# Splitting the output-projection weights ahead of time in DRAM scratch, with retimed output-projection jobs and Pool help in the last layer norm

A Trainium2 kernel in Tile, reviewed for correctness before it was run.

## The reference

~~~python
import jax, jax.numpy as jnp
from jax import lax
import numpy as np
D_MODEL = 1024
BATCH = 1
SEQ = 1024
DEPTH = 2
DEC_BATCH = 8
DEC_SEQ = 1
PAST_LEN = 1024
PAGE_SIZE = 128
N_META = 16
N_A = DEPTH // 2
N_B = DEPTH - N_A
POOL_WINDOWS = (2, 4, 8, 16)
N_POOL_GROUPS = len(POOL_WINDOWS)
POOL_GC = D_MODEL // N_POOL_GROUPS
MAX_POOL = max(POOL_WINDOWS)
POOL_STATE = MAX_POOL - 1
HEAD_DIM = 64
N_HEADS = D_MODEL // HEAD_DIM
N_KV_HEADS = 4
GROUP = N_HEADS // N_KV_HEADS
KV_DIM = N_KV_HEADS * HEAD_DIM
WINDOW = 128
BLOCK = 128
ATTN_SCALE = HEAD_DIM ** -0.5
D_FF = 2816
CONV_W = 3
ALPHA = (2.0 * DEPTH) ** 0.25
BETA = (8.0 * DEPTH) ** -0.25
LN_EPS = 1e-5
NEG = -1e30
kernel_name = "yoco_pool_swa_sink_convffn_step"
def layer_norm(x, g, b):
    xf = x.astype(jnp.float32)
    mu = jnp.mean(xf, axis=-1, keepdims=True)
    var = jnp.mean(jnp.square(xf - mu), axis=-1, keepdims=True)
    y = (xf - mu) * lax.rsqrt(var + LN_EPS) * g.astype(jnp.float32) + b.astype(jnp.float32)
    return y.astype(x.dtype)
def pool_mixer(xs, w_pool, scale):
    L = xs.shape[1]
    xf = xs.astype(jnp.float32)
    cs = jnp.pad(jnp.cumsum(xf, axis=1), ((0, 0), (MAX_POOL, 0), (0, 0)))
    t = jnp.arange(L)
    parts = []
    for gi, w in enumerate(POOL_WINDOWS):
        ch = slice(gi * POOL_GC, (gi + 1) * POOL_GC)
        win = cs[:, MAX_POOL:MAX_POOL + L, ch] - cs[:, MAX_POOL - w:MAX_POOL - w + L, ch]
        cnt = jnp.minimum(w, t + 1).astype(jnp.float32)[None, :, None]
        parts.append(win / cnt - xf[..., ch])
    d = jnp.stack(parts, axis=2).astype(xs.dtype)
    y = jnp.einsum('blgc,gce->blge', d, w_pool).reshape(xs.shape)
    return y * scale
def conv_ffn(xs, prefix, w_in, conv_w, conv_b, w_out):
    S = xs.shape[1]
    gu = xs @ w_in
    g, u = gu[..., :D_FF], gu[..., D_FF:]
    gp = jnp.concatenate([prefix.astype(g.dtype), g], axis=1)
    c = conv_b
    for k in range(CONV_W):
        c = c + gp[:, k:k + S] * conv_w[k]
    h = jax.nn.silu(c) * u
    return h @ w_out, gp[:, -(CONV_W - 1):]
def sink_attention(q, k, v, mask, sinks):
    s = jnp.einsum('...qkgd,...skd->...kgqs', q, k).astype(jnp.float32) * ATTN_SCALE
    s = jnp.where(mask, s, NEG)
    sink = sinks.astype(jnp.float32).reshape(N_KV_HEADS, GROUP, 1, 1)
    m = jnp.maximum(jnp.max(s, axis=-1, keepdims=True), sink)
    e = jnp.exp(s - m)
    den = jnp.sum(e, axis=-1, keepdims=True) + jnp.exp(sink - m)
    p = (e / den).astype(v.dtype)
    return jnp.einsum('...kgqs,...skd->...qkgd', p, v)
def band_blocks(t, pad):
    B = t.shape[0]
    t = jnp.pad(t, ((0, 0), (pad, 0), (0, 0), (0, 0)))
    nb = t.shape[1] // BLOCK
    t = t.reshape(B, nb, BLOCK, N_KV_HEADS, HEAD_DIM)
    prev = jnp.pad(t[:, :-1], ((0, 0), (1, 0), (0, 0), (0, 0), (0, 0)))
    return jnp.concatenate([prev, t], axis=2)
def band_mask(nb, pad):
    n = jnp.arange(nb)[:, None, None]
    i = jnp.arange(BLOCK)[None, :, None]
    j = jnp.arange(2 * BLOCK)[None, None, :]
    qp = n * BLOCK + i
    kp = (n - 1) * BLOCK + j
    return (kp <= qp) & (qp - kp < WINDOW) & (kp >= pad)
def swa_prompt(x, k_band, v_band, mask, pad, w_q, b_q, sinks, w_o, b_o):
    B, L, _ = x.shape
    q = (x @ w_q + b_q).reshape(B, L, N_KV_HEADS, GROUP, HEAD_DIM)
    q = jnp.pad(q, ((0, 0), (pad, 0), (0, 0), (0, 0), (0, 0)))
    Lp = L + pad
    q = q.reshape(B, Lp // BLOCK, BLOCK, N_KV_HEADS, GROUP, HEAD_DIM)
    o = sink_attention(q, k_band, v_band, mask[None, :, None, None], sinks)
    o = o.reshape(B, Lp, N_HEADS * HEAD_DIM)[:, pad:]
    return o @ w_o + b_o
def swa_sample(x, k_all, v_all, mask, w_q, b_q, sinks, w_o, b_o):
    DB, S, _ = x.shape
    q = (x @ w_q + b_q).reshape(DB, S, N_KV_HEADS, GROUP, HEAD_DIM)
    o = sink_attention(q, k_all, v_all, mask[None, None, None], sinks)
    return o.reshape(DB, S, N_HEADS * HEAD_DIM) @ w_o + b_o
def setup_inputs(seed: int = 0) -> dict:
    key = jax.random.key(seed)
    ks = jax.random.split(key, 26)
    nrm = jax.random.normal
    f32 = jnp.float32
    kv_col_scale = jnp.concatenate([jnp.ones((KV_DIM,), f32), jnp.full((KV_DIM,), BETA, f32)])
    return {
        "x_prompt": nrm(ks[0], (BATCH, SEQ, D_MODEL), f32),
        "x_sample": nrm(ks[1], (DEC_BATCH, DEC_SEQ, D_MODEL), f32),
        "state_pool": nrm(ks[2], (N_A, DEC_BATCH, POOL_STATE, D_MODEL), f32),
        "state_conv": nrm(ks[3], (DEPTH, DEC_BATCH, CONV_W - 1, D_FF), f32),
        "state_k_win": nrm(ks[4], (DEC_BATCH, WINDOW, N_KV_HEADS, HEAD_DIM), f32),
        "state_v_win": nrm(ks[5], (DEC_BATCH, WINDOW, N_KV_HEADS, HEAD_DIM), f32),
        "meta_tokens": nrm(ks[6], (N_META, D_MODEL), f32),
        "pool_w": nrm(ks[7], (N_A, N_POOL_GROUPS, POOL_GC, POOL_GC), f32) * (POOL_GC ** -0.5) * BETA,
        "pool_scale": 1.0 + 0.1 * nrm(ks[8], (N_A, D_MODEL), f32),
        "w_kv": nrm(ks[9], (D_MODEL, 2 * KV_DIM), f32) * (D_MODEL ** -0.5) * kv_col_scale,
        "b_kv": 0.02 * nrm(ks[10], (2 * KV_DIM,), f32),
        "attn_w_q": nrm(ks[11], (N_B, D_MODEL, N_HEADS * HEAD_DIM), f32) * (D_MODEL ** -0.5),
        "attn_b_q": 0.02 * nrm(ks[12], (N_B, N_HEADS * HEAD_DIM), f32),
        "attn_sinks": 0.5 * nrm(ks[13], (N_B, N_HEADS), f32),
        "attn_w_o": nrm(ks[14], (N_B, N_HEADS * HEAD_DIM, D_MODEL), f32) * ((N_HEADS * HEAD_DIM) ** -0.5) * BETA,
        "attn_b_o": 0.02 * nrm(ks[15], (N_B, D_MODEL), f32),
        "ffn_w_in": nrm(ks[16], (DEPTH, D_MODEL, 2 * D_FF), f32) * (D_MODEL ** -0.5),
        "ffn_conv_w": nrm(ks[17], (DEPTH, CONV_W, D_FF), f32) * (CONV_W ** -0.5),
        "ffn_conv_b": 0.02 * nrm(ks[18], (DEPTH, D_FF), f32),
        "ffn_w_out": nrm(ks[19], (DEPTH, D_FF, D_MODEL), f32) * (D_FF ** -0.5) * BETA,
        "ln_mix_g": 1.0 + 0.05 * nrm(ks[20], (DEPTH, D_MODEL), f32),
        "ln_mix_b": 0.02 * nrm(ks[21], (DEPTH, D_MODEL), f32),
        "ln_ffn_g": 1.0 + 0.05 * nrm(ks[22], (DEPTH, D_MODEL), f32),
        "ln_ffn_b": 0.02 * nrm(ks[23], (DEPTH, D_MODEL), f32),
    }
def reference(x_prompt, x_sample, state_pool, state_conv, state_k_win, state_v_win,
              meta_tokens, pool_w, pool_scale, w_kv, b_kv,
              attn_w_q, attn_b_q, attn_sinks, attn_w_o, attn_b_o,
              ffn_w_in, ffn_conv_w, ffn_conv_b, ffn_w_out,
              ln_mix_g, ln_mix_b, ln_ffn_g, ln_ffn_b):
    B = x_prompt.shape[0]
    S = x_sample.shape[1]
    meta = jnp.broadcast_to(meta_tokens[None].astype(x_prompt.dtype), (B, N_META, D_MODEL))
    hp = jnp.concatenate([meta, x_prompt], axis=1)
    hs = x_sample
    L = hp.shape[1]
    pad = (-N_META) % BLOCK
    nb = (L + pad) // BLOCK
    new_pool_p, new_pool_s, new_conv_p, new_conv_s = [], [], [], []
    for layer in range(DEPTH):
        if layer < N_A:
            a = layer
            mix_p = pool_mixer(hp, pool_w[a], pool_scale[a])
            ps = jnp.concatenate([state_pool[a].astype(hs.dtype), hs], axis=1)
            mix_s = pool_mixer(ps, pool_w[a], pool_scale[a])[:, -S:]
            new_pool_p.append(hp[:, -POOL_STATE:])
            new_pool_s.append(ps[:, -POOL_STATE:])
        else:
            bi = layer - N_A
            mix_p = swa_prompt(hp, k_band, v_band, mask_p, pad, attn_w_q[bi], attn_b_q[bi],
                               attn_sinks[bi], attn_w_o[bi], attn_b_o[bi])
            mix_s = swa_sample(hs, k_all, v_all, mask_s, attn_w_q[bi], attn_b_q[bi],
                               attn_sinks[bi], attn_w_o[bi], attn_b_o[bi])
        hp = layer_norm(ALPHA * hp + mix_p, ln_mix_g[layer], ln_mix_b[layer])
        hs = layer_norm(ALPHA * hs + mix_s, ln_mix_g[layer], ln_mix_b[layer])
        zero_prefix = jnp.zeros((B, CONV_W - 1, D_FF), hp.dtype)
        f_p, c_p = conv_ffn(hp, zero_prefix, ffn_w_in[layer], ffn_conv_w[layer], ffn_conv_b[layer], ffn_w_out[layer])
        f_s, c_s = conv_ffn(hs, state_conv[layer], ffn_w_in[layer], ffn_conv_w[layer], ffn_conv_b[layer], ffn_w_out[layer])
        new_conv_p.append(c_p)
        new_conv_s.append(c_s)
        hp = layer_norm(ALPHA * hp + f_p, ln_ffn_g[layer], ln_ffn_b[layer])
        hs = layer_norm(ALPHA * hs + f_s, ln_ffn_g[layer], ln_ffn_b[layer])
        if layer == N_A - 1:
            kv_p = (hp @ w_kv + b_kv).reshape(B, L, 2, N_KV_HEADS, HEAD_DIM)
            k_p, v_p = kv_p[:, :, 0], kv_p[:, :, 1]
            new_k_p = k_p[:, -WINDOW:]
            new_v_p = v_p[:, -WINDOW:]
            k_band = band_blocks(k_p, pad)
            v_band = band_blocks(v_p, pad)
            mask_p = band_mask(nb, pad)
            kv_s = (hs @ w_kv + b_kv).reshape(hs.shape[0], S, 2, N_KV_HEADS, HEAD_DIM)
            k_all = jnp.concatenate([state_k_win.astype(hs.dtype), kv_s[:, :, 0]], axis=1)
            v_all = jnp.concatenate([state_v_win.astype(hs.dtype), kv_s[:, :, 1]], axis=1)
            new_k_s = k_all[:, -WINDOW:]
            new_v_s = v_all[:, -WINDOW:]
            qpos = jnp.arange(S)[:, None]
            kpos = (jnp.arange(WINDOW + S) - WINDOW)[None, :]
            mask_s = (kpos <= qpos) & (qpos - kpos < WINDOW)
    y_prompt = hp[:, N_META:]
    y_sample = hs
    return (y_prompt, y_sample,
            jnp.stack(new_pool_p), jnp.stack(new_pool_s),
            jnp.stack(new_conv_p), jnp.stack(new_conv_s),
            new_k_p, new_v_p, new_k_s, new_v_s)
_drawn_inputs = setup_inputs
def setup_inputs(seed=0):
    import zlib
    import numpy as np
    out = dict(_drawn_inputs(seed))
    spreads = {}
    factors = {'meta_tokens': 4.21,
     'attn_b_q': 64.0,
     'attn_sinks': 41.341,
     'attn_b_o': 3.982,
     'ffn_conv_b': 8.0}
    for name, (base, spread) in spreads.items():
        noise = np.random.default_rng([zlib.crc32(name.encode()), seed]).standard_normal(out[name].shape)
        drawn = base * np.exp(spread * noise) if base else spread * noise
        out[name] = __import__('jax').numpy.asarray(drawn.astype(out[name].dtype))
    for name, factor in factors.items():
        out[name] = (out[name] * factor).astype(out[name].dtype)
    return out
~~~

## The kernel before

This version passed the check below.

Parts that the change does not touch are left out, as marked.

~~~python
from contextlib import ExitStack, nullcontext
import concourse.bass as bass
import concourse.tile as tile
from concourse import mybir
from concourse._compat import with_exitstack
F32 = mybir.dt.float32
F32R = mybir.dt.float32r
AF = mybir.ActivationFunctionType
ALU = mybir.AluOpType
AX = mybir.AxisListType
P = 128
D = 1024
KT = D // P
SEQ = 1024
NMETA = 16
NS = 8
DFF = 2816
NF = DFF // P
ALPHA = 2.0 ** 0.5
EPS = 1e-5
NEG = -1e30
WINDOWS = (2, 4, 8, 16)
HALO = 16
CH = (2, 3, 3)
NCH = len(CH)
BLK0 = [sum(CH[:i]) for i in range(NCH)]
WP = [n * P for n in CH]
LEAD = [NMETA + NS] + [0] * (NCH - 1)
WX = [WP[i] + LEAD[i] for i in range(NCH)]
MOFF = NMETA - 2
NV = NS + 2
C_PSC = 0
C_LN = C_PSC + 8
C_CV = C_LN + 64
C_BQ = C_CV + 2 * 4 * NF
C_BK = C_BQ + 8
C_BO = C_BK + 2
NCOL = C_BO + 8
C_XS = 0
C_IC = C_XS + 8 * NS
C_SP = C_IC + 4 * NMETA
NCOL0 = C_SP + 4 * NS * 3
def r32(ap):
    return ap.bitcast(F32)
@with_exitstack
def trunk_kernel(ctx: ExitStack, tc: tile.TileContext, ins: dict, outs: dict):
    nc = tc.nc
    pool = ctx.enter_context(tc.tile_pool(name="sb", bufs=1))
    psum = ctx.enter_context(tc.tile_pool(name="ps", bufs=1, space=bass.MemoryType.PSUM))
    def bank(name, tag="mm"):
        return psum.tile([P, 512], F32, tag=tag, bufs=6 if tag == "mm" else 2, name=name)
    def tmp(shape, name, dt=F32):
        return pool.tile(shape, dt, tag="tmp", bufs=8, name=name)
    def ltmp(shape, name, dt=F32):
        return pool.tile(shape, dt, tag="lt", bufs=5, name=name)
    def tiny(shape, name):
        return pool.tile(shape, F32, tag="tiny", bufs=6, name=name)
    def hslot(shape, name, dt=F32R):
        return pool.tile(shape, dt, tag="h", bufs=12, name=name)
    cols = pool.tile([P, NCOL], F32, name="cols")
    ident = pool.tile([P, P], F32, name="ident")
    mask = pool.tile([P, 2, 256], F32, name="mask")
    nsink = pool.tile([P, 16], F32, name="nsink")
    sinkv = pool.tile([P, 2], F32, name="sinkv")
    ones = pool.tile([P, P], F32R, name="ones")
    epsc = pool.tile([P, 1], F32, name="epsc")
    cr = pool.tile([P, NF, NCH, 2], F32, name="carry")
    gs = pool.tile([P, NF, NS], F32, name="gs")
    pre = pool.tile([P, NF, NS], F32, name="pre")
    kb0 = pool.tile([P, 2, NMETA + NS], F32, name="kb0")
    q32 = pool.tile([P, 8, NV], F32, name="q32")
    def xh_tile(c, m, name, dt=F32R):
        return pool.tile([P, WX[c]], dt, tag=f"xh{c}_{m}", name=f"{name}{c}_{m}")
    xh = [[xh_tile(c, m, "xh") for m in range(KT)] for c in range(NCH)]
    xl = [pool.tile([P, KT, WX[c]], F32R, name=f"xl{c}") for c in range(NCH)]
    def col(i):
        return cols[:, i:i + 1]
    def load_w(src, name, tag="w", pieces=1, w=None):
        raw = pool.tile([P, 1024], F32, tag="raw", bufs=2, name=f"raw_{name}")
        nc.sync.dma_start(raw, src)
        if w is None:
            w = pool.tile([P, 2, 1024], F32R, tag=tag, bufs={"w": 4, "wo": 2}.get(tag, 1), name=f"w_{name}")
        n = 1024 // pieces
        for i in range(pieces):
            s = slice(i * n, (i + 1) * n)
            nc.scalar.copy(w[:, 0, s], raw[:, s])
            nc.gpsimd.tensor_tensor(w[:, 1, s], raw[:, s], r32(w[:, 0, s]), ALU.subtract)
        return w
    halves = tc.dram_tile([4, P, 2, 1024], F32, name="halves")
    def split_ahead():
        srcs = [ins["wk"][i] for i in range(2)] + [ins["wv"][:, 1024 * i:1024 * (i + 1)] for i in range(2)]
        for i, src in enumerate(srcs):
            for a, e in ((0, 384), (384, 768), (768, 1024)):
                lo = ltmp([P, e - a], f"sl{i}_{a}", F32R)
                nc.sync.dma_start(r32(lo), src[:, a:e])
                hi = ltmp([P, e - a], f"sh{i}_{a}", F32R)
                nc.scalar.copy(hi, r32(lo))
                nc.gpsimd.tensor_tensor(lo, r32(lo), r32(hi), ALU.subtract)
                nc.sync.dma_start(halves[i][:, 0, a:e], r32(hi))
                nc.sync.dma_start(halves[i][:, 1, a:e], r32(lo))
                yield
    def load_halves(i, name):
        w = pool.tile([P, 2, 1024], F32R, tag="w", bufs=4, name=f"w_{name}")
        nc.sync.dma_start(r32(w), halves[i])
        return w
    def mm3(out, wts, movs):
        n = len(wts)
        for k in range(n):
            (wh, wl), (mh, ml) = wts[k], movs[k]
            nc.tensor.matmul(out, lhsT=wh, rhs=mh, start=(k == 0), stop=False)
            nc.tensor.matmul(out, lhsT=wh, rhs=ml, start=False, stop=False)
            nc.tensor.matmul(out, lhsT=wl, rhs=mh, start=False, stop=(k == n - 1))
    def wparts(w, nk=KT):
        return [(w[:, 0, k * P:(k + 1) * P], w[:, 1, k * P:(k + 1) * P]) for k in range(nk)]
    def xparts(c, c0, c1):
        return [(xh[c][k][:, c0:c1], xl[c][:, k, c0:c1]) for k in range(KT)]
    def colsum(parts, W, name, on_pe, own=False, split=False, pairs=False, step=KT):
        ps = bank(f"ps_{name}", "ln")[:, :W]
        if on_pe:
            n = KT // 2 if pairs else KT
            for k in range(n):
                if pairs:
                    t = hslot([P, W], f"pr{k}_{name}", F32)
                    (nc.gpsimd if k < n // 2 else nc.vector).tensor_tensor(t, parts(2 * k), parts(2 * k + 1), ALU.add)
                else:
                    t = parts(k)
                nc.tensor.matmul(ps, lhsT=r32(ones), rhs=t, start=(k == 0), stop=(k == n - 1))
            return ps
        s = [None, None]
        for m in range(0, KT, 2):
            i = m // 2 % 2
            a, b = parts(m), parts(m + 1)
            eng = nc.vector if split and i else nc.gpsimd
            if s[i] is None:
                s[i] = a if own else ltmp([P, W], f"s{i}_{name}")
                eng.tensor_tensor(s[i], a, b, ALU.add)
            else:
                eng.tensor_tensor(s[i], s[i], a, ALU.add)
                eng.tensor_tensor(s[i], s[i], b, ALU.add)
            if (m + 2) % step == 0 and m + 2 < KT:
                yield
        s, s1 = s
        nc.gpsimd.tensor_tensor(s, s, s1, ALU.add)
        sh = ltmp([P, W], f"sh_{name}", F32R)
        sl = ltmp([P, W], f"sl_{name}", F32R)
        nc.scalar.copy(sh, s)
        nc.vector.tensor_tensor(sl, s, r32(sh), ALU.subtract)
        nc.tensor.matmul(ps, lhsT=ones, rhs=sh, start=True, stop=False)
        nc.tensor.matmul(ps, lhsT=ones, rhs=sl, start=False, stop=True)
        return ps
    def exp_tables():
        tc.keep_in_program_order(nc.scalar.preload_act_table_set("natural_log_exp_and_others"))
    marks = []
    def layer_norm(*args, **kw):
        for _ in ln_steps(*args, **kw):
            pass
    def ln_steps(z, W, lni, c, xo, name, out=None, on_pe=False, on_pool=(), lnexp=False, split=False, fin=False):
        again = isinstance(z, list)
        if not again:
            zt, z = z, [z[:, m, :] for m in range(KT)]
        mu = yield from colsum(lambda m: z[m], W, "mu" + name, on_pe, split=split, pairs=fin)
        yield
        def sq(m):
            zm = z[m]
            d = nc.vector.tensor_tensor(zm, zm, mu, ALU.subtract)
            if m == KT - 1:
                marks.append(d.ins)
            t = (hslot if fin else ltmp)([P, W], f"sq_{name}_{m}", F32)
            nc.scalar.activation(t, zm, AF.Square)
            return t
        var = yield from colsum(sq, W, "var" + name, on_pe, own=True, split=split, step=2 if again else KT)
        yield
        rstd = ltmp([P, W], f"rstd_{name}")
        if lnexp:
            nc.scalar.activation(rstd, var, AF.Ln, bias=epsc)
            nc.scalar.activation(rstd, rstd, AF.Exp, scale=-0.5)
        else:
            nc.scalar.activation(rstd, var, AF.Sqrt, bias=epsc)
            nc.vector.reciprocal(rstd, rstd)
        yield
        for m in range(KT):
            g, b = col(C_LN + 16 * lni + m), col(C_LN + 16 * lni + 8 + m)
            zm = z[m]
            y = ltmp([P, W], f"y_{name}_{m}") if again else zm
            if m in on_pool:
                nc.gpsimd.tensor_tensor(y, zm, rstd, ALU.mult)
                zm = y
                if again:
                    xh[c][m] = xh_tile(c, m, "xa")
                if fin:
                    nc.gpsimd.tensor_scalar(zm, zm, g, b, ALU.mult, ALU.add)
                else:
# ... lines 193 to 212 left out
    def acc_tile(c, W, name):
        return pool.tile([P, KT, W], F32, tag=f"acc{c}", name=name)
    def pool_raw(c, g):
        Wr = HALO + WP[c]
        r0 = NMETA + BLK0[c] * P
        raw = pool.tile([P, 2, Wr], F32, tag="wo" if g == 3 else "raw", bufs=2, name=f"praw{c}_{g}")
# ... lines 219 to 221 left out
    raw0 = pool.tile([P, KT, W0], F32, tag="acc1", name="raw0")
# ... lines 223 to 241 left out
    def pool_chunk(c):
        W = WX[c]
# ... lines 244 to 249 left out
        def sums(g):
            raws[g] = raw0[:, 2 * g:2 * g + 2, :] if c == 0 else pool_raw(c, g)
            for kk in range(2):
                k = 2 * g + kk
                mk = hslot if c and g == 3 else tmp
                bufs = [mk([P, HALO + Ws], f"pt{i}_{c}_{k}", F32) for i in range(1 if g == 0 else 2)]
                cur, sh, lo, i = raws[g][:, kk, :], 1, 0, 0
# ... lines 257 to 292 left out
        for g in range(4):
            with tc.issue_after(last[g - 1]) if c == 0 and g else nullcontext():
                if g < 3:
                    sums(g)
# ... lines 297 to 302 left out
    def ffn_pre(L):
        st = pool.tile([P, NF, 2, NS], F32, tag="tmp", bufs=8, name=f"st{L}")
# ... lines 305 to 312 left out
    def ffn(L, first_w):
        gx0 = [0 if L == 0 or c else MOFF for c in range(NCH)]
        ux0 = [0 if L == 0 or c else NMETA for c in range(NCH)]
        lead = [WX[c] - ux0[c] - WP[c] for c in range(NCH)]
        UW = [WX[c] - ux0[c] for c in range(NCH)]
        wg, wu = first_w
        hts, wos, acc = {}, {}, {}
        def ffn1(f, c, wg, wu):
            W, WG, n = UW[c], WX[c] - gx0[c], WP[c]
            pg = bank(f"pg{L}_{f}_{c}")[:, :WG]
            mm3(pg, wparts(wg), xparts(c, gx0[c], WX[c]))
            pu = bank(f"pu{L}_{f}_{c}")[:, :W]
            mm3(pu, wparts(wu), xparts(c, ux0[c], WX[c]))
            w0, w1, w2, b = (col(cvc(L, j, f)) for j in range(4))
            ct = tmp([P, W], f"c{L}_{f}_{c}")
            if c == 0 and L == 0:
                ns = NMETA + n
                g = tmp([P, 2 + ns], f"g{L}_{f}_{c}")
                nc.gpsimd.memset(g[:, 0:2], 0.0)
                nc.scalar.copy(g[:, 2:2 + NMETA], pg[:, :NMETA])
                nc.scalar.copy(gs[:, f, :], pg[:, NMETA:NMETA + NS])
                nc.scalar.copy(g[:, 2 + NMETA:], pg[:, NMETA + NS:])
                t1 = tmp([P, ns], f"t{L}_{f}_{c}")
                nc.gpsimd.tensor_scalar(t1, g[:, 0:ns], w0, b, ALU.mult, ALU.add)
                nc.vector.scalar_tensor_tensor(t1, g[:, 1:1 + ns], w1, t1, ALU.mult, ALU.add)
                nc.vector.scalar_tensor_tensor(ct[:, :NMETA], g[:, 2:2 + NMETA], w2, t1[:, :NMETA], ALU.mult, ALU.add)
                nc.vector.scalar_tensor_tensor(ct[:, NMETA + NS:], g[:, 2 + NMETA:], w2, t1[:, NMETA:], ALU.mult, ALU.add)
            else:
                ns = n
                g = tmp([P, 2 + n], f"g{L}_{f}_{c}")
                if c == 0:
                    nc.scalar.copy(g[:, 0:2], pg[:, 0:2])
                    nc.scalar.copy(gs[:, f, :], pg[:, 2:2 + NS])
                else:
                    nc.gpsimd.tensor_copy(g[:, 0:2], cr[:, f, c - 1, :])
                nc.scalar.copy(g[:, 2:], pg[:, WG - n:])
                cc = ct[:, lead[c]:]
                nc.gpsimd.tensor_scalar(cc, g[:, 0:n], w0, b, ALU.mult, ALU.add)
                nc.vector.scalar_tensor_tensor(cc, g[:, 1:1 + n], w1, cc, ALU.mult, ALU.add)
                nc.vector.scalar_tensor_tensor(cc, g[:, 2:], w2, cc, ALU.mult, ALU.add)
            nc.gpsimd.tensor_copy(cr[:, f, c, :], g[:, ns:ns + 2])
            if c == 0:
                nc.vector.scalar_tensor_tensor(ct[:, lead[0] - NS:lead[0]], gs[:, f, :], w2, pre[:, f, :], ALU.mult, ALU.add)
            silu.append(nc.scalar.activation(ct, ct, AF.Silu).ins)
            nc.vector.tensor_tensor(ct, ct, pu, ALU.mult)
            ht = hslot([P, 2, W], f"h{L}_{f}_{c}")
            nc.scalar.copy(ht[:, 0, :], ct)
            nc.vector.tensor_tensor(ht[:, 1, :], ct, r32(ht[:, 0, :]), ALU.subtract)
            hts[f, c] = ht
        def ffn2(gi, c):
            fs = (2 * gi, 2 * gi + 1)
            W = UW[c]
            if gi == 0:
                acc[c] = acc_tile(c, W, f"acc{L}_{c}")
            for m in range(KT):
                ps = bank(f"po{L}_{gi}_{c}_{m}")[:, :W]
                wts = [(wos[f][:, 0, m * P:(m + 1) * P], wos[f][:, 1, m * P:(m + 1) * P]) for f in fs]
                mm3(ps, wts, [(hts[f, c][:, 0, :], hts[f, c][:, 1, :]) for f in fs])
                a = acc[c][:, m, :]
                if gi == 0:
                    h, l = r32(xh[c][m][:, ux0[c]:]), r32(xl[c][:, m, ux0[c]:])
                    nc.vector.scalar_tensor_tensor(a, h, ALPHA, ps, ALU.mult, ALU.add)
                    nc.vector.scalar_tensor_tensor(a, l, ALPHA, a, ALU.mult, ALU.add)
                else:
                    nc.vector.tensor_tensor(a, a, ps, ALU.add)
        def ffn2_last(gi, c):
            f0, f1 = 2 * gi, 2 * gi + 1
            W, n, done = UW[c], 4, {}
            def part(m, f, start):
                if start:
                    done[m] = bank(f"po{L}_{gi}_{c}_{m}")[:, :W]
                ms = slice(m * P, (m + 1) * P)
                ht = hts[f, c]
                for i, (s, t) in enumerate(((0, 0), (0, 1), (1, 0))):
                    nc.tensor.matmul(done[m], lhsT=wos[f][:, s, ms], rhs=ht[:, t, :], start=(start and i == 0), stop=(not start and i == 2))
            for m in range(n):
                part(m, f0, True)
            for m in range(KT):
                if m >= n:
                    part(m, f0, True)
                part(m, f1, False)
                nc.vector.tensor_tensor(acc[c][:, m, :], acc[c][:, m, :], done[m], ALU.add)
        def ffn_ln(c):
            o0 = 0 if c == 0 else NS + BLK0[c] * P
            fin = L == 1 and c == NCH - 1
            return ln_steps(acc[c], UW[c], 2 * L + 1, c, ux0[c], f"f{L}{c}", out=outs["yT"][:, :, o0:o0 + UW[c]] if L == 1 else None,
                            on_pe=fin, on_pool=() if fin else (6, 7), lnexp=c >= NCH - 2, split=True, fin=fin)
        def load_wo(f, tag="wo"):
            wos[f] = load_w(ins["wout"][L, f], f"wo{L}_{f}", tag)
        def load_in(f, tag="w"):
            return load_w(ins["win"][L, f], f"g{L}_{f}", tag), load_w(ins["win"][L, NF + f], f"u{L}_{f}", tag)
        win = {0: first_w, 1: load_in(1), 2: load_in(2, "wo")}
        for c in range(NCH):
            for f in range(3):
                ffn1(f, c, *win[f])
        win[3] = load_in(3)
        load_wo(0)
        load_wo(1)
        gi = 0
        ahead = split_ahead() if L == 0 else iter(())
        for f in range(3, NF - 2):
            win[f + 1] = load_in(f + 1)
            for c in range(NCH):
                ffn1(f, c, *win[f])
                if c == 1 and f > 4:
                    with tc.issue_after(silu[-1]):
                        next(ahead, 0)
            if f == 3 or f % 2 == 0:
                for c in range(NCH):
                    ffn2(gi, c)
                gi += 1
                load_wo(2 * gi)
                load_wo(2 * gi + 1)
        win[NF - 1] = load_in(NF - 1)
        lns = []
        for c in range(NCH):
            ffn1(NF - 2, c, *win[NF - 2])
            if c == 0:
                for cc in range(NCH):
                    ffn2(gi, cc)
                load_wo(NF - 2)
                load_wo(NF - 1)
            ffn1(NF - 1, c, *win[NF - 1])
            if c == NCH - 1:
                exp_tables()
                for _ in lns[0]:
                    if L == 1:
                        break
            ffn2_last(gi + 1, c)
            lns = lns + [ffn_ln(c)]
            if c == NCH - 2:
                for _ in range(2):
                    next(lns[-1])
            else:
                if L == 1 and c == NCH - 1:
                    next(lns[1])
                    next(lns[1])
                    with tc.issue_after(marks[-1]):
                        for _ in lns[0]:
                            pass
                for _ in lns[-1]:
                    pass
                lns = []
        nc.sync.dma_start(outs["ncp"][L], cr[:, :, NCH - 1, :])
        nc.sync.dma_start(outs["ncs"][L], gs)
    first = None
    exp_tables()
    for c in range(NCH):
        z = pool_chunk(c)
        layer_norm(z, WX[c], 0, c, 0, f"m0{c}", on_pe=(c < 2), on_pool=(6, 7), lnexp=True)
        if c == 1:
            first = (load_w(ins["win"][0, 0], "g0_0"), load_w(ins["win"][0, NF], "u0_0"))
            ffn_pre(0)
    for t, n in ((ident, "ident"), (mask, "mask"), (nsink, "sinkb")):
        nc.sync.dma_start(t, ins[n])
    nc.sync.dma_start(sinkv[:80], ins["sinkv"])
    nc.gpsimd.tensor_scalar(nsink, nsink, -1.0, None, ALU.mult)
    ffn(0, first)
    nc.sync.dma_start(outs["npp"], ins["xtail"])
    nc.sync.dma_start(outs["nps"][:, :14 * D], ins["spn"][:, D:])
    nc.sync.dma_start(outs["nps"][:, 14 * D:], ins["xsn"])
    nc.sync.dma_start(outs["nco"], ins["sco"])
    nc.sync.dma_start(outs["kold"], ins["kn"][:, 256:])
    nc.sync.dma_start(outs["vold"], ins["vn"][:, 256:])
    KS = [pool.tile([P, 2, 9 * P], F32R, tag="wo", bufs=2, name=f"KS{c}") for c in range(2)]
    V0 = pool.tile([P, 1 + CH[0], 2, 256], F32R, tag="acc0", name="V0")
    V1 = pool.tile([P, 8 - CH[0], 2, 256], F32R, tag="acc2", name="V1")
    def vblk(b):
        return V0[:, b] if b <= CH[0] else V1[:, b - 1 - CH[0]]
    bvb = hslot([P, 256], "bvb", F32)
    nc.sync.dma_start(bvb, ins["bv"])
    wk = [load_halves(i, f"wk{i}") for i in range(2)]
    wv = [load_halves(2 + i, f"wv{i}") for i in range(2)]
    for i in range(2):
        nc.gpsimd.memset(r32(KS[i][:, :, :P]), 0.0)
    nc.gpsimd.memset(r32(V0[:, 0]), 0.0)
    def proj_k(c, i):
        ps = bank(f"pk{c}_{i}")[:, :WX[c]]
        mm3(ps, wparts(wk[i]), xparts(c, 0, WX[c]))
        b = col(C_BK + i)
        if c == 0:
            n0 = LEAD[0]
            nc.scalar.activation(kb0[:, i, :n0], ps[:, :n0], AF.Identity, bias=b)
        d0 = P + BLK0[c] * P
        segs = [(LEAD[c], WX[c], d0)] + ([(0, LEAD[0], 0)] if c == 0 else [])
        for a, e, o in segs:
            for hf in range(2):
                rs, os_ = slice(64 * hf, 64 * hf + 64), slice(64 - 64 * hf, 128 - 64 * hf)
                hi = KS[i][rs, hf, o:o + e - a]
                nc.scalar.activation(hi, ps[rs, a:e], AF.Identity, bias=b[rs])
                nc.vector.scalar_tensor_tensor(KS[i][os_, hf, o:o + e - a], ps[rs, a:e], b[rs], r32(hi), ALU.add, ALU.subtract)
        if c == NCH - 1:
            kt = tmp([P, P], f"kout{i}")
            nc.scalar.activation(kt, ps[:, WX[c] - P:], AF.Identity, bias=b)
            nc.sync.dma_start(outs["kp"][:, i, :], kt)
    vb0 = ltmp([P, 256], "vb0")
    def proj_v(c):
        blks = ([(0, 0, LEAD[0])] if c == 0 else []) + [(1 + BLK0[c] + j, LEAD[c] + j * P, P) for j in range(CH[c])]
        for bi, x0, M in blks:
            ps = bank(f"pv{bi}")
# ... lines 513 to 527 left out
    O = {}
# ... lines 529 to 561 left out
    def att_s(u, q):
# ... lines 563 to 567 left out
        for i in range(2):
            o = ps[:, 256 * i:256 * i + 256]
            kk = KS[t // 4][:, i, kb * P:kb * P + 256]
            nc.tensor.matmul(o, lhsT=q.q1[:, i, j * P:(j + 1) * P], rhs=kk, start=True, stop=False)
            nc.tensor.matmul(o, lhsT=q.q2[:, i, j * P:(j + 1) * P], rhs=kk, start=False, stop=True)
        ns = nsink[:, 2 * t:2 * t + 2]
        nc.gpsimd.tensor_copy(e[:, :, 256], ns)
# ... lines 575 to 583 left out
        c, t, j = u
        tp = bank(f"tp{c}_{t}_{j}")
        for k in range(2):
            for i in range(2):
                nc.tensor.transpose(out=tp[:, k * 256 + i * P:k * 256 + (i + 1) * P], in_=e[:, i, k * P:(k + 1) * P], identity=ident)
        ph, pl = (ring[:, k, :] for k in next(slots))
        nc.scalar.copy(ph, tp)
        nc.vector.tensor_tensor(pl, tp, r32(ph), ALU.subtract)
        return ph, pl
    def att_v(u, ph, pl):
        c, t, j = u
        kb = BLK0[c] + j
        vs = slice((t // 4) * P, (t // 4 + 1) * P)
        if j == 0:
            O[c, t] = hslot([P, 2, WP[c] + (NV if c == 0 else 0)], f"o{c}_{t}")
        o = O[c, t]
        av = bank(f"av{c}_{t}_{j}")[:, :256]
        n = 0
        for k in range(2):
            V = vblk(kb + k)
            for s, p_ in ((0, ph), (0, pl), (1, ph)):
                nc.tensor.matmul(av, lhsT=V[:, s, vs], rhs=p_[:, k * 256:(k + 1) * 256], start=(n == 0), stop=(n == 5))
                n += 1
        a = (NV if c == 0 else 0) + j * P
        parts = [(slice(64 * i, 64 * i + 64), av[64 * i:64 * i + 64, i * P:(i + 1) * P]) for i in range(2)]
        for rs, src in parts:
            nc.scalar.copy(o[rs, 0, a:a + P], src)
        for rs, src in parts:
            nc.vector.tensor_tensor(o[rs, 1, a:a + P], src, r32(o[rs, 0, a:a + P]), ALU.subtract)
    def load_state(i):
        kv = pool.tile([P, 2, NS, P], F32, tag="w", bufs=4, name=f"kv{i}")
        nc.sync.dma_start(kv[:, 0], ins["kst"][i])
        nc.sync.dma_start(kv[:, 1], ins["vst"][i])
        nc.gpsimd.tensor_copy(kv[:, 0, :, 0], kb0[:, i, NMETA:NMETA + NS])
        nc.sync.dma_start(kv[0:1, 1, :, :], vb0[NMETA:NMETA + NS, i * P:(i + 1) * P])
        return kv
    def att_virtual(i, kv):
        NR = NV * 8
        kst, vst = kv[:, 0], kv[:, 1]
        qb = tmp([P, NV, 8], f"qb{i}")
        nc.gpsimd.memset(qb, 0.0)
        for hf in range(2):
            rs = slice(64 * hf, 64 * hf + 64)
            nc.vector.tensor_copy(qb[rs, :, 4 * hf:4 * hf + 4], q32[rs, 4 * i:4 * i + 4, :].rearrange("p g v -> p v g"))
        yield
        ps = bank(f"vs{i}")
        vmask = tmp([P, P], f"vmask{i}")
        nc.sync.dma_start(vmask[:NR], ins["vmask"])
        nc.tensor.matmul(ps[:NMETA, :16], lhsT=kb0[:, i, :NMETA], rhs=qb[:, :2, :], start=True, stop=True)
        for v in range(2, NV):
            nc.tensor.matmul(ps[:, v * 8:v * 8 + 8], lhsT=kst[:, v - 2, :], rhs=qb[:, v, :], start=True, stop=True)
        st = tmp([P, NR], f"vst{i}")
        nc.gpsimd.memset(st[:, :16], 0.0)
        nc.vector.tensor_copy(st[:NMETA, :16], ps[:NMETA, :16])
        nc.vector.tensor_copy(st[:, 16:], ps[:, 16:NR])
        yield
        tp = bank(f"vt{i}")
        nc.tensor.transpose(out=tp[:NR, :P], in_=st, identity=ident)
        e = tmp([P, P], f"ve{i}")
        mx = tiny([P, 4], f"vm{i}")
        sk = sinkv[:NR, i:i + 1]
        nc.vector.tensor_tensor_reduce(e[:NR], tp[:NR, :P], vmask[:NR], 0.125, sk, ALU.add, ALU.max, mx[:NR, 0:1])
        nc.gpsimd.tensor_scalar(mx[:NR, 1:2], mx[:NR, 0:1], -1.0, None, ALU.mult)
        nc.scalar.activation(e[:NR], e[:NR], AF.Exp, bias=mx[:NR, 1:2], accum_out=mx[:NR, 2:3])
        nc.scalar.activation(mx[:NR, 3:4], sk, AF.Exp, bias=mx[:NR, 1:2])
        nc.gpsimd.tensor_tensor(mx[:NR, 2:3], mx[:NR, 2:3], mx[:NR, 3:4], ALU.add)
        nc.vector.reciprocal(mx[:NR, 2:3], mx[:NR, 2:3])
        nc.vector.tensor_scalar(e[:NR], e[:NR], mx[:NR, 2:3], None, ALU.mult)
        yield
        tp2 = bank(f"vt2{i}")
        nc.tensor.transpose(out=tp2[:, :NR], in_=e[:NR], identity=ident[:NR, :NR])
        pt = tmp([P, NR], f"vp{i}")
        nc.vector.tensor_copy(pt, tp2[:, :NR])
        yield
        av = bank(f"vav{i}")
        nc.tensor.matmul(av[:, :16], lhsT=vb0[:NMETA, i * P:(i + 1) * P], rhs=pt[:NMETA, :16], start=True, stop=True)
        for v in range(2, NV):
            nc.tensor.matmul(av[:, v * 8:v * 8 + 8], lhsT=vst[:, v - 2, :], rhs=pt[:, v * 8:v * 8 + 8], start=True, stop=True)
        avr = av[:, :NR].rearrange("p (v g) -> p v g", g=8)
        for g in range(4):
            for hf in range(2):
                rs = slice(64 * hf, 64 * hf + 64)
                o = O[0, 4 * i + g]
                nc.scalar.copy(o[rs, 0, :NV], avr[rs, :, 4 * hf + g])
                nc.vector.tensor_tensor(o[rs, 1, :NV], avr[rs, :, 4 * hf + g], r32(o[rs, 0, :NV]), ALU.subtract)
    def o_weights(c, half, mp):
        return load_w(ins["wo"][half, mp], f"wo_{c}_{half}_{mp}", pieces=2)
    def o_piece(c, half, m, w, z):
        x0 = MOFF if c == 0 else 0
        W = WX[c] - x0
        ps = bank(f"pz{c}_{half}_{m}", "ln")[:, :W]
        o = (m % 2) * 512
        wts = [(w[:, 0, o + k * P:o + (k + 1) * P], w[:, 1, o + k * P:o + (k + 1) * P]) for k in range(4)]
        mm3(ps, wts, [(O[c, 4 * half + t][:, 0, :], O[c, 4 * half + t][:, 1, :]) for t in range(4)])
        if half == 0:
            y = tmp([P, W], f"zx{c}_{m}")
            nc.scalar.activation(y, r32(xh[c][m][:, x0:]), AF.Identity, bias=col(C_BO + m), scale=ALPHA)
            nc.vector.scalar_tensor_tensor(y, r32(xl[c][:, m, x0:]), ALPHA, y, ALU.mult, ALU.add)
            z.append(xh_tile(c, m, "z", F32)[:, :W])
            nc.vector.tensor_tensor(z[m], y, ps, ALU.add)
        else:
            nc.vector.tensor_tensor(z[m], z[m], ps, ALU.add)
    def later_kv():
        for _ in proj_v(1):
            pass
        yield
        for i in range(2):
            proj_k(2, i)
            yield
        for _ in proj_v(2):
            yield
    for i in range(2):
        proj_k(0, i)
    for _ in proj_v(0):
        pass
    for i in range(2):
        proj_k(1, i)
    heads = [(c, t) for c in range(NCH) for t in range(8)]
    ring = pool.tile([P, 6, 512], F32R, tag="acc1", name="ring")
    slots = iter([(k, k + 1) for _ in range(64) for k in (4, 0, 2)])
    early = ring[:, :4, :].rearrange("p (a b) c -> p a (b c)", a=2)
    wq = {0: load_w(ins["wq"][0], "wq0", pieces=2, w=early)}
    qs = {heads[0]: Q(0, 0, wq[0])}
    qs[heads[0]].slice(24)
    fill = later_kv()
    next(fill)
    nc.sync.dma_start(outs["knew"], kb0[:, :, NMETA:NMETA + NS])
    nc.sync.dma_start(outs["vnew"], vb0[NMETA:NMETA + NS, :])
    exp_tables()
    LAG_T, LAG_V = 3, 5
    units = [(c, t, j) for c, t in heads for j in range(CH[c])]
    es, pts, side, jobs = {}, {}, [], []
    for c in range(NCH):
        base = units.index((c, 0, 0))
        jobs += [(base + 6 * CH[c] + 2 + m, c, 0, m) for m in range(KT)]
        jobs += [(base + 8 * CH[c] + LAG_V + 3 * m // 2, c, 1, m) for m in range(KT)]
    wo, za, lns = {}, {}, []
    def want_wo(i):
        if i < len(jobs) and jobs[i][1:] not in wo:
            _, c, half, m = jobs[i]
            w = o_weights(c, half, m // 2)
            wo[c, half, m], wo[c, half, m + 1] = w, w
    def run_job(i):
        _, c, half, m = jobs[i]
        if (half, m) == (0, 0):
            za[c] = []
        o_piece(c, half, m, wo[c, half, m], za[c])
        if (half, m) == (1, KT - 1):
            lns.append(ln_steps(za[c], WX[c] - (MOFF if c == 0 else 0), 2, c, MOFF if c == 0 else 0, f"m1{c}", lnexp=True, on_pool=(1, 3, 5, 7)))
    ji = 0
    for n in range(len(units) + LAG_V + 1):
        if n < len(units):
            c, t, j = units[n]
            h = heads.index((c, t))
            if h + 1 < len(heads):
                nc_, nt_ = heads[h + 1]
                if j == 0:
                    wq[h + 1] = load_w(ins["wq"][nt_], f"wq{h + 1}", pieces=2, w=early if h == 0 else None)
                    qs[nc_, nt_] = Q(nc_, nt_, wq[h + 1])
                if c == 0 and j == 0 and t in (3, 5):
                    kv = load_state(t // 4)
                qs[nc_, nt_].slice(24 * (j + 1) // CH[c])
            if c == 0 and j == 0 and t in (3, 7):
                side.append((n, att_virtual(t // 4, kv)))
            es[n] = att_s(units[n], qs[c, t])
        if 0 <= n - LAG_T < len(units):
            pts[n - LAG_T] = att_t(units[n - LAG_T], es.pop(n - LAG_T))
        if 0 <= n - LAG_V < len(units):
            att_v(units[n - LAG_V], *pts.pop(n - LAG_V))
        next(fill, 0)
        if n % 3 == 0:
            for g in lns:
                next(g, 0)
        for n0, g in list(side):
            if (n - n0 < 3 or n - n0 >= LAG_V + 1) and next(g, 0) == 0:
                side.remove((n0, g))
        if ji < len(jobs) and n >= jobs[ji][0] - 3:
            want_wo(ji)
        if ji < len(jobs) and n >= jobs[ji][0]:
            want_wo(ji + 1)
            want_wo(ji + 2)
            run_job(ji)
            ji += 1
    first = None
    while ji < len(jobs):
        want_wo(ji)
        want_wo(ji + 2)
        if ji == len(jobs) - 4:
            first = (load_w(ins["win"][1, 0], "g1_0"), load_w(ins["win"][1, NF], "u1_0"))
        run_job(ji)
        ji += 1
    for g in lns:
        for _ in g:
            pass
    ffn_pre(1)
    ffn(1, first)
_OUTS = {
    "yT": (P, KT, NS + SEQ), "npp": (15, D), "nps": (NS, 15 * D), "ncp": (2, P, NF, 2), "ncs": (2, P, NF, NS),
    "nco": (2 * NS, DFF), "kold": (NS, 127 * 256), "vold": (NS, 127 * 256), "kp": (P, 2, P), "vp": (P, 256),
    "knew": (P, 2, NS), "vnew": (NS, 256),
}
def _lay_out(inputs):
    import numpy as np
    a = {k: np.asarray(v) for k, v in inputs.items()}
    f = np.float32
    o = {}
    def fm(x):
        return x.T.reshape(-1, P, x.shape[0]).transpose(1, 0, 2)
    xp, xs, meta = a["x_prompt"][0], a["x_sample"][:, 0], a["meta_tokens"]
    o["xq"] = fm(np.concatenate([np.zeros((HALO, D), f), meta, xp], 0))
    sp = a["state_pool"][0]
    spf = sp.reshape(NS, 15, KT, P).transpose(3, 2, 0, 1)
    o["sp"] = spf[:, 4:]
    o["spn"] = sp.reshape(NS, 15 * D)
    o["xsn"] = xs
    o["xtail"] = xp[-15:]
    o["sc"] = a["state_conv"].reshape(2, NS, 2, NF, P).transpose(0, 4, 3, 2, 1)
    o["sco"] = a["state_conv"][:, :, 1].reshape(2 * NS, DFF)
    o["kst"] = a["state_k_win"].transpose(2, 3, 0, 1).reshape(2, P, NS, P)
    o["vst"] = a["state_v_win"].reshape(NS, P, 2, P).transpose(2, 1, 0, 3)
    o["kn"] = a["state_k_win"].reshape(NS, P * 256)
    o["vn"] = a["state_v_win"].reshape(NS, P * 256)
# ... lines 806 to 810 left out
    o["wq"] = wq.transpose(2, 4, 1, 0, 3, 5).reshape(8, P, 1024)
    wo = a["attn_w_o"][0].reshape(2, 2, 4, 64, KT, P)
    wo = wo.transpose(0, 4, 1, 3, 2, 5).reshape(2, 4, 2, P, 4, P)
    o["wo"] = wo.transpose(0, 1, 3, 2, 4, 5).reshape(2, 4, P, 1024)
    o["win"] = a["ffn_w_in"].reshape(2, KT, P, 2 * NF, P).transpose(0, 3, 2, 1, 4).reshape(2, 2 * NF, P, 1024)
    o["wout"] = a["ffn_w_out"].reshape(2, NF, P, 1024)
# ... lines 817 to 844 left out
def kernel(**inputs):
# ... lines 846 to 850 left out
    ins = {k: nc.dram_tensor(f"in_{k}", v.shape, F32, kind="ExternalInput").ap() for k, v in arrays.items()}
    outs = {k: nc.dram_tensor(f"out_{k}", s, F32, kind="ExternalOutput").ap() for k, s in _OUTS.items()}
    with tile.TileContext(nc, schedule_with_timeline_sim=True) as tc:
        trunk_kernel(tc, ins, outs)
    res = _run(nc, [{f"in_{k}": v for k, v in arrays.items()}], core_ids=[0]).results[0]
# ... lines 856 to 873 left out
~~~

## The change

The change takes the hi/lo splitting of the output-projection weights out of the busy tail of the attention phase for the last chunk. During the first layer's FFN, `split_ahead` now also splits the eight `wo` blocks into the DRAM tile `halves`, called twice per `f` rather than once. The last chunk then fetches ready halves with one DMA through `load_halves`. The output-projection jobs are spaced one per unit, and two feature tiles of the final layer norm move to the Pool engine.

~~~diff
--- before.py
+++ after.py
@@ -85,11 +85,12 @@
             s = slice(i * n, (i + 1) * n)
             nc.scalar.copy(w[:, 0, s], raw[:, s])
             nc.gpsimd.tensor_tensor(w[:, 1, s], raw[:, s], r32(w[:, 0, s]), ALU.subtract)
         return w
-    halves = tc.dram_tile([4, P, 2, 1024], F32, name="halves")
+    halves = tc.dram_tile([12, P, 2, 1024], F32, name="halves")
     def split_ahead():
         srcs = [ins["wk"][i] for i in range(2)] + [ins["wv"][:, 1024 * i:1024 * (i + 1)] for i in range(2)]
+        srcs += [ins["wo"][i // 4, i % 4] for i in range(8)]
         for i, src in enumerate(srcs):
             for a, e in ((0, 384), (384, 768), (768, 1024)):
                 lo = ltmp([P, e - a], f"sl{i}_{a}", F32R)
                 nc.sync.dma_start(r32(lo), src[:, a:e])
@@ -395,9 +396,9 @@
         def ffn_ln(c):
             o0 = 0 if c == 0 else NS + BLK0[c] * P
             fin = L == 1 and c == NCH - 1
             return ln_steps(acc[c], UW[c], 2 * L + 1, c, ux0[c], f"f{L}{c}", out=outs["yT"][:, :, o0:o0 + UW[c]] if L == 1 else None,
-                            on_pe=fin, on_pool=() if fin else (6, 7), lnexp=c >= NCH - 2, split=True, fin=fin)
+                            on_pe=fin, on_pool=(6, 7), lnexp=c >= NCH - 2, split=True, fin=fin)
         def load_wo(f, tag="wo"):
             wos[f] = load_w(ins["wout"][L, f], f"wo{L}_{f}", tag)
         def load_in(f, tag="w"):
             return load_w(ins["win"][L, f], f"g{L}_{f}", tag), load_w(ins["win"][L, NF + f], f"u{L}_{f}", tag)
@@ -413,9 +414,9 @@
         for f in range(3, NF - 2):
             win[f + 1] = load_in(f + 1)
             for c in range(NCH):
                 ffn1(f, c, *win[f])
-                if c == 1 and f > 4:
+                if c and f > 3:
                     with tc.issue_after(silu[-1]):
                         next(ahead, 0)
             if f == 3 or f % 2 == 0:
                 for c in range(NCH):
@@ -666,8 +667,10 @@
                 o = O[0, 4 * i + g]
                 nc.scalar.copy(o[rs, 0, :NV], avr[rs, :, 4 * hf + g])
                 nc.vector.tensor_tensor(o[rs, 1, :NV], avr[rs, :, 4 * hf + g], r32(o[rs, 0, :NV]), ALU.subtract)
     def o_weights(c, half, mp):
+        if c == NCH - 1:
+            return load_halves(4 + 4 * half + mp, f"wo_{c}_{half}_{mp}")
         return load_w(ins["wo"][half, mp], f"wo_{c}_{half}_{mp}", pieces=2)
     def o_piece(c, half, m, w, z):
         x0 = MOFF if c == 0 else 0
         W = WX[c] - x0
@@ -714,10 +717,10 @@
     units = [(c, t, j) for c, t in heads for j in range(CH[c])]
     es, pts, side, jobs = {}, {}, [], []
     for c in range(NCH):
         base = units.index((c, 0, 0))
-        jobs += [(base + 6 * CH[c] + 2 + m, c, 0, m) for m in range(KT)]
-        jobs += [(base + 8 * CH[c] + LAG_V + 3 * m // 2, c, 1, m) for m in range(KT)]
+        for half, at in ((0, base + 6 * CH[c] + 3), (1, base + 8 * CH[c] + LAG_V)):
+            jobs += [(at + m, c, half, m) for m in range(KT)]
     wo, za, lns = {}, {}, []
     def want_wo(i):
         if i < len(jobs) and jobs[i][1:] not in wo:
             _, c, half, m = jobs[i]
~~~

## The check

The check is the build for the chip, then a run in the instruction-level simulator with its race detector on. The run must end, and the outputs must be finite and agree with the reference within bounds. The ways it can end:

A. it passes
B. a data race: two accesses to the same memory (SBUF, PSUM or DRAM) that nothing orders, a PSUM bank conflict among them
C. a semaphore race: a wait that different increments can meet, or an increment or clear that is not ordered with a wait and can change what the wait sees
D. deadlock or hang: instructions wait on each other for ever, whether the build finds the cycle, the simulator stops, or the run times out
E. NaN or inf turns up in an output or on the way
F. wrong values: finite, but they differ from the reference by more than the check allows
G. a read of memory that was never written or still holds another tile's data, or an access out of bounds
H. the build refuses the kernel: no space, an operand or instruction that the hardware rules do not allow, or a check of the builder such as low-precision accumulation
I. the chip stops the program with an error

## The review, before the run

**DRAM scratch `halves`: least trust.** The writer is `split_ahead`, and the readers are the `load_halves(i)` calls. Tile orders a read after the writes that overlap it, but it cannot supply a write that was never emitted.

- Pieces needed: `srcs` now has 2 + 2 + 8 = 12 entries. Each is cut into three pieces (`(0, 384), (384, 768), (768, 1024)`) with one `yield` per piece, so 36 resumptions are needed.
- Calls made: the only consumer is `next(ahead, 0)` under `if c and f > 3:` inside `for f in range(3, NF - 2)`. `NF` is 2816 / 128 = 22, so `f` runs 3..19 and `f > 3` leaves 16 values. `c` is 1 or 2. That gives 32 calls.
- The old form made 15 calls for 12 pieces, so it had slack. The new form is four short.
- `ahead` is local to `ffn`, and nothing after the loop drains it. In layer 1 it is `iter(())`.

Thirty-two pieces fill sources 0..9 and the first two pieces of source 10. Two regions are never written: `halves[10][:, :, 768:1024]` and all of `halves[11]`.

Both are read. For `c == NCH - 1`, `o_weights` returns `load_halves(4 + 4 * half + mp, ...)`. Half 1 with `mp = 2` gives index 10, and `mp = 3` gives index 11.

In `o_piece`, `m = 4` uses columns 0..511 of block 10 and is sound. `m = 5` uses columns 512..1023, so its k = 2 and k = 3 weights are unwritten. `m = 6` and `m = 7` use only block 11. The simulator fills unwritten memory with NaN, so `ps` and then `z[5..7]` of chunk 2 become NaN. The layer norm sums over all eight feature tiles, so every column of that chunk follows, and then layer 1's FFN and `yT`.

The build probably does not object. `halves` has writers and a place, and only a sub-region lacks them.

**Other suspicions, checked**

- `lt` slots (5) in the FFN loop: each piece takes `lo` and `hi`, and both are released after their store DMAs. No layer norm runs inside that loop. Safe.
- `issue_after(silu[-1])` for c = 2: `silu` was appended by the `ffn1` just before. The edge points backwards. Safe.
- `w` slots (4): `load_halves` uses the same tag and shape as `load_w`. At n = 15 the live tiles are `kv1`, `wq8` and two `wo` tiles, which makes four. `kv0` goes free at n = 13, before the second `wo` tile. In the tail, two `wo` tiles plus `first` also make four. Fits.
- Job times against `O`: c = 0 half 0 starts at n = 15. `att_virtual(0)` writes `O[0, 0..3]` by n = 13, and side work runs before jobs within a trip. Half 1 of c = 0 really starts at n = 23, after virtual 1 ends at n = 21. For c = 1 and 2, half 1 starts at base + 8·CH + 5, one trip after the last `att_v`. Safe.
- `h` slots (12): `O[1, 4]` is first written at n = 33 and `O[2, 4]` at n = 57, after the previous chunk's half-1 jobs (done at n = 30 and n = 52) free their tiles. Safe.
- PSUM tag `ln` (2 banks): chunk 1's layer norm now starts at n = 54 rather than 57. It holds one bank for `mu` until about n = 66, and `o_piece` cycles through the other. Safe.
- `lt` with two layer norms overlapping: chunk 0's `rstd` plus four tiles of chunk 1 make five. Fits.
- `on_pool=(6, 7)` with `fin`: `zm`, `rstd`, `g` and `b` are all in SBUF, so Pool never touches PSUM. The `if fin:` branch for Pool already exists. Safe.
- Hi/lo numerics: `split_ahead` uses the same copy and subtract as `load_w`, so blocks 4..9 carry identical values.

The remaining doubt is the form of the report: the NaN itself, or a refusal of the unwritten read. Zero-filled scratch would give wrong finite values instead.

A 4%, B 1%, C 1%, D 2%, E 50%, F 6%, G 34%, H 2%, I 0%

Forecast: E

## The result

The version produced NaN or inf.

~~~text
NonfiniteError: halves_102 has 65536 nan elements, 25%
~~~

## The repair

A later version passed the same check. Against the failing version:

~~~diff
--- before.py
+++ after.py
@@ -409,19 +409,19 @@
         win[3] = load_in(3)
         load_wo(0)
         load_wo(1)
         gi = 0
         ahead = split_ahead() if L == 0 else iter(())
         for f in range(3, NF - 2):
             win[f + 1] = load_in(f + 1)
             for c in range(NCH):
                 ffn1(f, c, *win[f])
-                if c and f > 3:
+                if c or f > 15:
                     with tc.issue_after(silu[-1]):
                         next(ahead, 0)
             if f == 3 or f % 2 == 0:
                 for c in range(NCH):
                     ffn2(gi, c)
                 gi += 1
                 load_wo(2 * gi)
                 load_wo(2 * gi + 1)
         win[NF - 1] = load_in(NF - 1)
~~~

## Why

**The fault.** The change makes the producer longer and raises its number of calls, but not by enough.

`split_ahead` is a generator. Each resumption handles one piece of one source and then reaches `yield`. The line `srcs += [ins["wo"][i // 4, i % 4] for i in range(8)]` takes the list from 4 sources to 12. With three pieces each, `(0, 384), (384, 768), (768, 1024)`, 36 resumptions are needed.

The only line that resumes it is `next(ahead, 0)`, now under `if c and f > 3:` in `for f in range(3, NF - 2)`. `NF` is 22, so `f` runs 3 to 19. The condition holds for 16 values of `f` and two values of `c`, which is 32 calls. Nothing drains the generator afterwards, and in layer 1 `ahead` is `iter(())`. The version before had 15 calls for 12 pieces.

The 32 calls complete sources 0 to 9 and the first two pieces of source 10. Columns 768 to 1023 of `halves[10]`, in both halves, and all of `halves[11]` have no writer.

**How the message comes about.** For the last chunk `o_weights` calls `load_halves(4 + 4 * half + mp, ...)`, which copies a whole block with `nc.sync.dma_start(r32(w), halves[i])`.

- A block has 128 × 2 × 1024 = 262144 elements.
- The unwritten part of block 10 has 128 × 2 × 256 = 65536 elements.
- That is 25%, exactly as in "halves_102 has 65536 nan elements, 25%".

Block 11 would have shown 100%, and the whole 12-block tile about 10%. So the figures single out a read of block 10. It is also the first read to touch an unwritten part, since half 1 with `mp` = 2 precedes `mp` = 3 in code order. The simulator's NaN fill is what makes the gap visible at that load.

**The repair.** It changes one condition to `if c or f > 15:`. Chunks 1 and 2 now call at every `f` from 3 to 19, which gives 34 calls. Chunk 0 adds a call at `f` = 16 to 19, which gives 4 more. The total is 38 calls for 36 pieces. Every region is written, and the two spare calls return the default.

This cures the fault: the missing work is now emitted. By the count, the added chunk-0 calls alone would reach exactly 36, while starting at `f` = 3 alone would reach only 34. Neither half was run alone.

The new job times, `on_pool=(6, 7)`, the size of `halves` and the new branch in `o_weights` are untouched by the repair, and the repaired version passed. They are not the cause.

**Not settled.** The message does not name the instruction or the block; both follow from the arithmetic. How far the NaN would have spread past the load was not run.

## On a chip

By the code, yes: the last chunk's output projection would multiply by whatever bytes lay in the unwritten part of `halves`, so the later prompt positions would be wrong unless those bytes happened to be the right ones, with nothing in the code to report it. What DRAM scratch holds at that moment on a chip is not shown, so the size and form of the error are open.

## The review in hindsight

The review was right, and the deciding step was counting both sides: "so 36 resumptions are needed" against "That gives 32 calls", followed by noting that nothing after the loop drains `ahead`. It then named the exact unwritten regions, and the tool's 65536 elements are the first of them.

Its path to the symptom was longer than the real one. It traced the NaN through `ps`, `z[5..7]` and the layer norm to `yT`, whereas the message already names `halves`, the source of the load. Working out the size of the unwritten part against one block would have given 25% before the run. It left the choice between the NaN report and a refused read open at 50% to 34%; the count itself could not decide that.

## What to carry to other kernels

When a generator is resumed from another loop to spread its work, count its yields against the calls that the loop's conditions really allow, and do it again whenever the list it walks grows. A default such as `next(ahead, 0)` hides spare calls, and a shortage of calls raises nothing in Python either, so drain the generator after the loop, ahead of the first read of what it writes, or assert there that it is exhausted. When a NaN report gives an element count and a share, match them to the shape of each read; here that pointed to one piece of one block.
